# A change to a kernel

A Trainium2 kernel in Tile. Each change is traced through the code before it is run; then its result is given, and at the end why.

## The inputs

From the reference program:

~~~python
D_MODEL = 1024
BATCH = 1
SEQ = 1024
DEPTH = 2
N_EVEN = (DEPTH + 1) // 2
N_ODD = DEPTH // 2
SSD_HEADS = 16
SSD_HEAD_DIM = 64
SSD_INNER = SSD_HEADS * SSD_HEAD_DIM
SSD_GROUPS = 4
SSD_STATE = 128
SSD_CONV = 4
SSD_CONV_PAD = (2, 1)
SSD_CHUNK = 128
SSD_XBC = SSD_INNER + 2 * SSD_GROUPS * SSD_STATE
SC_WIDTH = 1024
SC_CONV = 3
MLA_HEADS = 8
MLA_Q_RANK = 256
MLA_KV_RANK = 128
MLA_NOPE = 64
MLA_ROPE = 32
MLA_V = 64
MLA_WIDTH = MLA_HEADS * MLA_V
ROPE_THETA = 10000.0
ATTN_BLOCK = 128
ATTN_SCALE = (MLA_NOPE + MLA_ROPE) ** -0.5
POOL_WINDOWS = (2, 4, 8, 16)
POOL_GROUP = 128
POOL_WIDTH = POOL_GROUP * len(POOL_WINDOWS)
EPS = 1e-5
ALPHA = (2 * DEPTH) ** 0.25
BETA = (8 * DEPTH) ** -0.25
EVEN_SIZES = (SSD_INNER, SSD_XBC, 2 * SSD_HEADS, SC_WIDTH, SC_WIDTH, SC_WIDTH, SC_WIDTH)
ODD_SIZES = (MLA_Q_RANK, MLA_KV_RANK, MLA_ROPE, MLA_WIDTH, POOL_WIDTH, POOL_WIDTH)
EVEN_PROJ = sum(EVEN_SIZES)
ODD_PROJ = sum(ODD_SIZES)
EVEN_OUT = SSD_INNER + SC_WIDTH
~~~

## The kernel

This version passes the check below. Parts that the changes do not touch are left out, as marked.

~~~python
from contextlib import ExitStack
import numpy as np
import concourse.bass as bass
import concourse.tile as tile
from concourse import mybir
from concourse._compat import with_exitstack
F32 = mybir.dt.float32
F32R = mybir.dt.float32r
I32 = mybir.dt.int32
AF = mybir.ActivationFunctionType
ALU = mybir.AluOpType
AX = mybir.AxisListType
PSUM = bass.MemoryType.PSUM
DRAM = bass.MemoryType.DRAM
P = 128
S = 1024
D = 1024
KD = D // P
HALF = 512
NB = S // P
G = 4
# ... lines 22 to 27 left out
def col_range(key):
    kd = key[0]
    if kd == "X":
        return 1024 + 128 * key[1]
    if kd == "B":
        return 2048 + 128 * key[1]
    if kd == "C":
        return 2560 + 128 * key[1]
    if kd == "br":
        return 3104 + 1024 * key[1] + 128 * key[2]
    raise KeyError(key)
def wtile(inputs, key):
    kd = key[0]
    w0 = np.asarray(inputs["ev_w_in"])[0]
    if kd == "Z":
        t = w0[512 * key[2]:512 * key[2] + 512, 256 * key[1]:256 * key[1] + 256]
        return t.reshape(4, P, 256).transpose(1, 0, 2).reshape(P, 1024)
    if kd == "O":
        return np.asarray(inputs["ev_w_out"])[0][128 * key[1]:128 * key[1] + 128]
    if kd == "I":
        t = np.asarray(inputs["od_w_in"])[0][:, key[1]:key[1] + 128]
    else:
        c = col_range(key)
# ... lines 51 to 63 stand in the diff
    def tile_steps(key):
        return [("fm", key, kk) for kk in range(KD)]
    def to_front(keys):
        n = 0
        while n < len(queue) and queue[n][2] != 0:
            n += 1
        queue[n:n] = [s for key in keys for s in tile_steps(key)]
    def pull(n):
        for _ in range(min(n, len(queue))):
            ops.append(queue.pop(0))
    for key in (("B", 0), ("C", 0), ("X", 0), ("X", 1)):
        queue += tile_steps(key)
# ... lines 76 to 82 stand in the diff
        ops.append(("z0", g))
        pull(FB)
        for c in range(NB):
            ops.append(("p2", g, c))
            ops.append(("z", g, c))
            pull(F2)
            if (g, c) == ROPE_AT:
                ops.append(("rope",))
            if c > 0:
                ops.append(("p2s", g, c - 1))
# ... lines 93 to 117 stand in the diff
    for op in main_plan():
        if op[0] == "z0":
            seq += [("Z", op[1], 0), ("Z", op[1], 1)]
        elif op[0] == "fm" and op[2] == 0:
            seq.append(op[1])
    seq += [("O", kk) for h in range(2) for kk in range(2 * KD)]
    seq += [("I", c) for c in ODD_ORDER]
# ... lines 125 to 131 stand in the diff
def pack(inputs):
    f = lambda n: np.asarray(inputs[n])
    x = f("x")[0]
    w = f("ev_w_in")[0]
    w1 = f("od_w_in")[0]
    tiles = [wtile(inputs, key) for key in weight_index()]
    vec = np.zeros((P, V_N), x.dtype)
    cw = f("ev_conv_w")[0]
    vec[:, V_CONVW:V_CONVW + 64] = cw.reshape(4, 16, P).transpose(2, 1, 0).reshape(P, 64)
    vec[:, V_CONVB:V_CONVB + 16] = f("ev_conv_b")[0].reshape(16, P).T
    vec[:, V_SCW:V_SCW + 24] = f("ev_sc_conv_w")[0].reshape(3, 8, P).transpose(2, 1, 0).reshape(P, 24)
    vec[:, V_NG:V_NG + 8] = f("ev_norm_g")[0].reshape(8, P).T
    vec[:, V_QG:V_QG + 2] = f("od_q_norm_g")[0].reshape(2, P).T
    vec[:, V_KVG:V_KVG + 1] = f("od_kv_norm_g")[0].reshape(1, P).T
    vec[:, V_PS:V_PS + 4] = f("od_pool_scale")[0].reshape(4, P).T
    vec[:32, V_DTB] = f("ev_dt_bias")[0].reshape(32)
    c = np.ascontiguousarray
    ident = np.eye(P, dtype=np.float32)
    up = np.triu(np.ones((P, P), np.float32))
    sgn = up - up.T
    consts = np.concatenate([ident, up, up.T, sgn, ident + np.float32(1)], axis=1)
    inv = np.zeros((4, 16), np.float32)
    for gi, win in enumerate(POOL_W):
        for e in range(16):
            pos = e if e < 8 else S - 16 + e
            lo, hi = max(pos - win // 2, 0), min(pos + win - win // 2, S)
# ... lines 158 to 163 left out
        "wt": c(np.stack(tiles)),
# ... lines 165 to 180 left out
def fl(ap):
    return ap.rearrange("p a b -> p (a b)")
def bc_last(ap, n):
    s = list(ap.shape)
    return ap.unsqueeze(len(s)).broadcast_to(s + [n])
def bc_mid(ap, axis, n):
    s = list(ap.shape)
    return ap.unsqueeze(axis).broadcast_to(s[:axis] + [n] + s[axis:])
class Weights:
# ... lines 190 to 199 stand in the diff
            self.raw[i] = raw
# ... lines 201 to 207 stand in the diff
            hi = self.pool.tile([P, 1024], F32R, name="whi", tag="whi", bufs=3)
            lo = self.pool.tile([P, 1024], F32R, name="wlo", tag="wlo", bufs=3)
            nc.scalar.copy(out=hi, in_=raw)
            nc.vector.tensor_tensor(out=lo, in0=raw, in1=hi.bitcast(F32), op=ALU.subtract)
# ... lines 212 to 217 stand in the diff
        self.split(i + 1 + self.ahead)
        self.used += 1
        return self.out.pop(i)
class K:
    pass
def setup(k):
    nc, tc, ctx, a = k.nc, k.tc, k.ctx, k.a
    k.const = ctx.enter_context(tc.tile_pool(name="const", bufs=1))
    k.big = ctx.enter_context(tc.tile_pool(name="big", bufs=8))
    k.dram = ctx.enter_context(tc.tile_pool(name="dr", bufs=1, space=DRAM))
    cs = k.const.tile([P, 640], F32, name="consts")
    k.ident, k.up, k.lo, k.sgn, k.onei = (cs[:, 128 * i:128 * i + 128] for i in range(5))
    k.vec = k.const.tile([P, V_N], F32, name="vec")
    def load_consts():
        nc.sync.dma_start(out=k.vec, in_=a["vec"])
# ... lines 233 to 236 left out
    k.ssq = k.const.tile([P, NB, G], F32, name="ssq")
    k.pa = ctx.enter_context(tc.tile_pool(name="psa", bufs=2, space=PSUM))
    k.pb = ctx.enter_context(tc.tile_pool(name="psb", bufs=4, space=PSUM))
def big(k, name):
    return k.big.tile([P, 4096], F32R, name=name, tag="big")
def view(t, n):
    return t.rearrange("p (a b) -> p a b", a=n)
# ... lines 244 to 252 left out
def rope_tables(k, tmp):
    nc, a = k.nc, k.a
    V = nc.vector
# ... lines 256 to 262 left out
    V.tensor_copy(out=posf, in_=posi)
    rest = t("ang")
    V.tensor_tensor(out=view(rest, NB), in0=bc_last(posf, 16), in1=bc_mid(invf, 1, NB), op=ALU.mult)
# ... lines 266 to 268 left out
    acc = t("racc")
    def turns(nn, v):
        V.tensor_scalar(out=nn, in0=v, scalar1=float(1.0 / two_pi), scalar2=mag, op0=ALU.mult, op1=ALU.add)
        V.tensor_scalar(out=nn, in0=nn, scalar1=mag, scalar2=None, op0=ALU.subtract)
    nn = t("rnn")
    for i, sh in enumerate((18, 6, None)):
# ... lines 275 to 289 left out
        V.scalar_tensor_tensor(out=ph, in0=nn, scalar=-P1, in1=ph, op0=ALU.mult, op1=ALU.add)
# ... lines 291 to 302 left out
        V.scalar_tensor_tensor(out=acc, in0=nn, scalar=-pc, in1=acc, op0=ALU.mult, op1=ALU.add)
    lim = 3.1415925
    V.tensor_scalar(out=acc, in0=acc, scalar1=lim, scalar2=-lim, op0=ALU.min, op1=ALU.max)
    V.scalar_tensor_tensor(out=nn, in0=acc, scalar=-1.0, in1=acc, op0=ALU.mult, op1=ALU.max)
    V.tensor_scalar(out=nn, in0=nn, scalar1=-1.0, scalar2=float(np.float32(np.pi / 2)), op0=ALU.mult, op1=ALU.add)
    nc.scalar.activation(out=k.sin2[:, :, 16:32], in_=view(acc, NB), func=AF.Sin)
    nc.scalar.activation(out=k.cos2[:, :, 0:16], in_=view(nn, NB), func=AF.Sin)
    V.tensor_copy(out=k.cos2[:, :, 16:32], in_=k.cos2[:, :, 0:16])
    V.tensor_scalar(out=k.sin2[:, :, 0:16], in0=k.sin2[:, :, 16:32], scalar1=-1.0, scalar2=None, op0=ALU.mult)
def mm3(nc, out, shi, slo, mhi, mlo, start, stop):
    nc.tensor.matmul(out, shi, mhi, start=start, stop=False)
    nc.tensor.matmul(out, shi, mlo, start=False, stop=False)
    nc.tensor.matmul(out, slo, mhi, start=False, stop=stop)
def mm6(nc, outs, shi, slo, mhis, mlos, start, stop):
    for out, mhi, mlo in zip(outs, mhis, mlos):
        nc.tensor.matmul(out, shi, mhi, start=start, stop=False)
        nc.tensor.matmul(out, shi, mlo, start=False, stop=False)
    for out, mhi in zip(outs, mhis):
        nc.tensor.matmul(out, slo, mhi, start=False, stop=stop)
def halves(t):
    return [t[:, 0:HALF], t[:, HALF:2 * HALF]]
# ... lines 324 to 328 left out
def dt_chain(k, tp, dtT):
    nc, a, sp = k.nc, k.a, k.dts_pool
    V = nc.vector
# ... lines 332 to 336 left out
    V.tensor_tensor(out=k.dsum, in0=dsk[:, 0:16], in1=dsk[:, 16:32], op=ALU.add)
# ... lines 338 to 343 left out
    X, e, s, s2, p = t("dx"), t("de"), t("dsv"), t("ds2"), t("dp")
    pv = view(pt, NB)
    nc.scalar.copy(out=view(X, NB), in_=pv[:, :, 0:32])
    V.tensor_tensor(out=view(X, NB), in0=pv[:, :, 32:64], in1=view(X, NB), op=ALU.add)
    V.scalar_tensor_tensor(out=e, in0=X, scalar=-1.0, in1=X, op0=ALU.mult, op1=ALU.max)
    nc.scalar.activation(out=e, in_=e, func=AF.Exp, scale=-1.0)
    V.tensor_scalar(out=s, in0=e, scalar1=2.0, scalar2=None, op0=ALU.add)
    V.reciprocal(out=s, in_=s)
    V.tensor_tensor(out=s, in0=s, in1=e, op=ALU.mult)
    V.tensor_tensor(out=s2, in0=s, in1=s, op=ALU.mult)
    V.tensor_scalar(out=p, in0=s2, scalar1=1.0 / 17.0, scalar2=None, op0=ALU.mult)
    for j in range(7, 0, -1):
        V.scalar_tensor_tensor(out=p, in0=p, scalar=1.0 / (2 * j + 1), in1=s2, op0=ALU.add, op1=ALU.mult)
    V.scalar_tensor_tensor(out=p, in0=p, scalar=1.0, in1=s, op0=ALU.add, op1=ALU.mult)
    V.tensor_scalar(out=X, in0=X, scalar1=0.0, scalar2=None, op0=ALU.max)
    dt = t("dt")
    V.scalar_tensor_tensor(out=dt, in0=p, scalar=2.0, in1=X, op0=ALU.mult, op1=ALU.add)
    da = t("da")
    V.scalar_tensor_tensor(out=view(da, NB), in0=view(dt, NB), scalar=-1.0, in1=bc_mid(aexp, 1, NB), op0=ALU.mult, op1=ALU.mult)
# ... lines 363 to 376 left out
    nc.scalar.copy(out=k.cs, in_=cp[:, 0:256])
# ... lines 378 to 380 left out
    V.tensor_tensor(out=dec, in0=cp[:, 256:512], in1=k.cs, op=ALU.subtract)
    nc.scalar.activation(out=dec, in_=dec, func=AF.Exp)
    V.tensor_scalar(out=dt, in0=dt, scalar1=0.25, scalar2=None, op0=ALU.mult)
    V.tensor_tensor(out=k.dw, in0=dec, in1=dt, op=ALU.mult)
    dtv = view(dt, NB)
    V.tensor_scalar(out=dt, in0=dt, scalar1=0.5, scalar2=None, op0=ALU.mult)
    V.tensor_tensor(out=k.dtb, in0=dtv[:, :, 0:16], in1=dtv[:, :, 16:32], op=ALU.add)
    V.tensor_tensor(out=k.dtd, in0=dtv[:, :, 0:16], in1=dtv[:, :, 16:32], op=ALU.subtract)
    k.crow = k.dram.tile([NB, 2, 16 * P], F32, name="crow")
    rowT = big(k, "rowT").bitcast(F32)[:32, 0:NB * P].rearrange("p (c l) -> p c l", c=NB)
    for q in range(2):
        rp = k.pb.tile([P, 512], F32, name="rps", tag="pb")
        for c in range(4):
            nc.tensor.transpose(out=rp[:32, P * c:P * c + P], in_=k.cs[:, 32 * (4 * q + c):32 * (4 * q + c) + 32], identity=k.ident)
        nc.scalar.copy(out=fl(rowT[:, 4 * q:4 * q + 4]), in_=rp[:32])
    nc.sync.dma_start(out=k.crow.rearrange("c d (h l) -> (d h) c l", l=P), in_=rowT)
def split(nc, hi, lo, src, lo_eng, scale=None):
    if scale is None:
        nc.scalar.copy(out=hi, in_=src)
        lo_eng.tensor_tensor(out=lo, in0=src, in1=hi.bitcast(F32), op=ALU.subtract)
    else:
        nc.scalar.mul(out=hi, in_=src, mul=scale)
        nc.vector.scalar_tensor_tensor(out=lo, in0=src, scalar=scale, in1=hi.bitcast(F32), op0=ALU.mult, op1=ALU.subtract)
def layer0_main(k):
    nc, tc, a = k.nc, k.tc, k.a
    V, A, GP, PE = nc.vector, nc.scalar, nc.gpsimd, nc.tensor
    W = k.W
# ... lines 408 to 434 stand in the diff
            W.load(1)
# ... lines 436 to 445 stand in the diff
    k.sin2 = k.const.tile([P, NB, 32], F32, name="sin2")
    tp = cs4 = dw4 = ecs4 = et4 = None
    def op_dt():
        nonlocal tp, cs4, dw4, ecs4, et4
        dt_finish()
        dctx.close()
# ... lines 452 to 458 stand in the diff
        return cvp.tile([P, 512], F32, name=name, tag="cv", bufs=CVB)
    def t1(name, dt=F32):
        return tp.tile([P, 256], dt, name=name, tag="t1", bufs=4)
    groups = [dict() for _ in range(G)]
    def conv_half(ps, idx, dst, h):
        w = lambda j: k.vec[:, V_CONVW + 4 * idx + j:V_CONVW + 4 * idx + j + 1]
        lo = HALF * h
        acc = cv("cacc")
        A.activation(out=acc, in_=ps[:, lo:lo + HALF], func=AF.Identity, bias=k.vec[:, V_CONVB + idx:V_CONVB + idx + 1], scale=w(2))
        for j, sh in ((1, -1), (0, -2), (3, 1)):
            a0 = -sh if h == 0 and sh < 0 else 0
            a1 = HALF - sh if h == 1 and sh > 0 else HALF
            V.scalar_tensor_tensor(out=acc[:, a0:a1], in0=ps[:, lo + a0 + sh:lo + a1 + sh], scalar=w(j), in1=acc[:, a0:a1], op0=ALU.mult, op1=ALU.add)
        th = cv("cth")
        A.activation(out=th, in_=acc, func=AF.Tanh, scale=0.5)
        if dst is None:
            dst = acc
# ... lines 476 to 481 stand in the diff
            g, j = key[1] // 2, key[1] % 2
            st = groups[g]
            if j == 0 and "xfm" not in st:
                st["xfm"] = view(big(k, "xfm").bitcast(F32), 4)
            for h in range(2):
                conv_half(ps, key[1], st["xfm"][:, j, HALF * h:HALF * h + HALF], h)
        elif kd in ("B", "C"):
            g, q = key[1], "BC".index(kd)
            st = groups[g]
            if "xfm" not in st:
                st["xfm"] = view(big(k, "xfm").bitcast(F32), 4)
            if "bc" not in st:
# ... lines 494 to 500 stand in the diff
            hs = [slice(0, HALF), slice(HALF, S)]
            if q == 1:
                br["u"] = t4("bru")
                A.copy(out=br["u"], in_=ps)
# ... lines 505 to 521 stand in the diff
            else:
                for h in range(2):
                    th = cv("brt")
                    A.activation(out=th, in_=ps[:, hs[h]], func=AF.Tanh, scale=0.5)
                    V.scalar_tensor_tensor(out=th, in0=th, scalar=1.0, in1=ps[:, hs[h]], op0=ALU.add, op1=ALU.mult)
                    acc = br["a"][h]
                    GP.tensor_tensor(out=acc, in0=acc, in1=th, op=ALU.mult)
                    nc.sync.dma_start(out=k.ybd[j, :, hs[h]], in_=acc)
    live = {}
    def op_fm(key, kk):
        if kk == 0:
# ... lines 533 to 539 stand in the diff
    def op_z0(g):
        st = groups[g]
        st["zw"] = (W.get(("Z", g, 0)), W.get(("Z", g, 1)))
        zx = big(k, "zx").bitcast(F32)
        st["zs"], st["xtm"] = view(zx[:, 0:2048], NB), view(zx[:, 2048:4096], NB)
        st["hin"] = view(big(k, "hin").bitcast(F32), NB)
    def op_z(g, c):
        st = groups[g]
        h, o = c // 4, (c % 4) * P
# ... lines 549 to 555 stand in the diff
    def s_cols(c):
        return slice(256 if c == NB - 1 else 0, 256 if c == 0 else 512)
    def h_cols(c):
        return slice(256 if c == 0 else 0, 256 if c == NB - 1 else 512)
    def dirs(cols):
        return slice(cols.start // 256, cols.stop // 256)
    def op_p2(g, c):
        st = groups[g]
        g4 = slice(4 * g, 4 * g + 4)
        hin = st["hin"]
        ps = k.pb.tile([P, 512], F32, name="xps", tag="pb")
        for j in range(3):
            PE.transpose(out=ps[:, P * j:P * j + P], in_=st["xfm"][:, j, P * c:P * c + P], identity=k.ident)
        A.copy(out=st["xtm"][:, c, :], in_=ps[:, 0:256])
        bhl = t1("bhl", F32R)
        bh, bl = bhl[:, 0:P], bhl[:, P:256]
        split(nc, bh, bl, ps[:, 256:384], V)
        xd = t2("xd")
# ... lines 574 to 576 left out
        V.tensor_tensor(out=xd.rearrange("p (q h d) -> p q h d", q=2, h=HPG)[:, d], in0=bc_mid(xv, 1, d.stop - d.start), in1=bc_last(dw4[:, c, d, g4], HD), op=ALU.mult)
# ... lines 578 to 580 left out
    def op_p2s(g, c):
        st = groups[g]
# ... lines 583 to 595 left out
    def op_p2b(g):
        st = groups[g]
# ... lines 598 to 603 left out
    def op_p3f(g, c):
        st = groups[g]
        g4 = slice(4 * g, 4 * g + 4)
        blk = slice(P * c, P * c + P)
# ... lines 608 to 612 left out
        hs = slice(512 * g, 512 * g + 512)
# ... lines 614 to 616 left out
        for h in range(HPG):
            hh = 4 * g + h
            sl = slice(P * h, P * h + P)
# ... lines 620 to 622 left out
        V.tensor_tensor(out=E, in0=E, in1=tb, op=ALU.max)
        A.activation(out=E, in_=E, func=AF.Exp, scale=-1.0)
        V.tensor_tensor(out=E, in0=E, in1=Dm, op=ALU.mult)
        cb = tb[:, P:256]
        A.copy(out=cb, in_=cbp[:, P:256])
        V.tensor_tensor(out=cb, in0=cbp[:, 0:P], in1=cb, op=ALU.add)
        V.tensor_tensor(out=cb, in0=cb, in1=k.onei, op=ALU.mult)
        V.tensor_tensor(out=view(E, HPG), in0=view(E, HPG), in1=bc_mid(cb, 1, HPG), op=ALU.mult)
# ... lines 631 to 633 left out
    def op_p3x(g, c):
        st = groups[g]
# ... lines 636 to 639 left out
        xs = t2("xs", F32R)
# ... lines 641 to 644 left out
    def op_p3b(g, c):
        st = groups[g]
        f = st.pop(("f", c))
        g4 = slice(4 * g, 4 * g + 4)
        blk = slice(P * c, P * c + P)
# ... lines 650 to 656 left out
        V.tensor_tensor(out=tov, in0=yov, in1=bc_last(ecs4[:, c, d, g4], HD), op=ALU.mult)
        yd = k.pb.tile([P, 512], F32, name="yd", tag="pb")
        for h in range(HPG):
            sl = slice(P * h, P * h + P)
            PE.matmul(yd[:, sl], f["Mh"][:, sl], f["xs"][:, h].rearrange("p q d -> p (q d)"), start=True, stop=False)
            PE.matmul(yd[:, P * h:P * h + HD], f["Ml"][:, sl], f["xs"][:, h, 0, :], start=False, stop=True)
        ta = t1("ta")
        GP.tensor_tensor(out=view(ta, HPG), in0=view(st["xtm"][:, c, :], HPG), in1=bc_last(k.dsum[:, g4], HD), op=ALU.mult)
        for q in range(d.start, d.stop):
            GP.tensor_tensor(out=ta, in0=to[:, 256 * q:256 * q + 256], in1=ta, op=ALU.add)
        ydv = yd.rearrange("p (h q d) -> p h q d", h=HPG, q=2)
        V.tensor_tensor(out=view(ta, HPG), in0=ydv[:, :, 0, :], in1=view(ta, HPG), op=ALU.add)
        V.tensor_tensor(out=view(ta, HPG), in0=ydv[:, :, 1, :], in1=view(ta, HPG), op=ALU.add)
        yg = t1("yg")
        GP.tensor_tensor(out=yg, in0=ta, in1=st["zs"][:, c, :], op=ALU.mult)
        A.activation(out=ta, in_=yg, func=AF.Square, accum_out=k.ssq[:, c, g:g + 1])
        nc.sync.dma_start(out=k.yad[c, :, 256 * g:256 * g + 256], in_=yg)
    def op_end():
        r = k.const.tile([P, NB], F32, name="rinv")
        V.tensor_reduce(out=r, in_=k.ssq, axis=AX.X, op=ALU.add)
        V.tensor_scalar(out=r, in0=r, scalar1=1.0 / (16 * 1024), scalar2=EPS, op0=ALU.mult, op1=ALU.add)
# ... lines 678 to 701 stand in the diff
        k.nc.vector.scalar_tensor_tensor(out=xr[:, sl], in0=xr[:, sl], scalar=ALPHA, in1=ps[n], op0=ALU.mult, op1=ALU.add)
def row_stats(k, pool, xr, ps=None):
    nc = k.nc
    V = nc.vector
    st6 = pool.tile([P, 2, 6], F32, name="st6", tag="st6", bufs=2)
    for n in range(2):
        sl = slice(HALF * n, HALF * n + HALF)
        if ps is not None:
            V.scalar_tensor_tensor(out=xr[:, sl], in0=xr[:, sl], scalar=ALPHA, in1=ps[n], op0=ALU.mult, op1=ALU.add)
        V.bn_stats(out=st6[:, n, :], in_=xr[:, sl])
    mv = pool.tile([P, 2], F32, name="mv", tag="mv", bufs=2)
    V.bn_aggr(out=mv, in_=st6)
    rs = pool.tile([P, 1], F32, name="rs", tag="rs", bufs=2)
    V.tensor_scalar(out=rs, in0=mv[:, 1:2], scalar1=EPS, scalar2=None, op0=ALU.add)
    nc.gpsimd.tensor_tensor(out=rs, in0=rs, in1=k.neghalf, op=ALU.pow)
    return mv[:, 0:1], rs
def outproj0(k):
    nc, tc, a = k.nc, k.tc, k.a
    V, A, GP, PE = nc.vector, nc.scalar, nc.gpsimd, nc.tensor
    W = k.W
    octx = ExitStack()
    pool = octx.enter_context(tc.tile_pool(name="op0", bufs=1))
# ... lines 724 to 737 stand in the diff
        nm = pool.tile([P, 1], F32, name="nm0", tag="nm0", bufs=2)
        V.tensor_scalar(out=nm, in0=mean, scalar1=-1.0, scalar2=None, op0=ALU.mult)
        A.activation(out=xr, in_=xr, func=AF.Identity, bias=nm)
        A.mul(out=xr, in_=xr, mul=rs)
        GP.tensor_tensor(out=xr, in0=xr, in1=lng, op=ALU.mult)
        GP.tensor_tensor(out=xr, in0=xr, in1=lnb, op=ALU.add)
        nc.sync.dma_start(out=k.x1d[c], in_=xr)
    def ln_t(c, xn):
        h, o = c // 4, (c % 4) * P
        if k.x1hi[h] is None:
            k.x1hi[h] = view(big(k, f"x1hi{h}"), KD)
            k.x1lo[h] = view(big(k, f"x1lo{h}"), KD)
        ps = k.pa.tile([P, 1024], F32, name="lnt2", tag="pa")
        for f in range(KD):
            PE.transpose(out=ps[:, P * f:P * f + P], in_=xn[:, P * f:P * f + P], identity=k.ident)
        split(nc, k.x1hi[h][:, :, o:o + P], k.x1lo[h][:, :, o:o + P], view(ps, KD), V)
    rows = {}
    for h in range(2):
        ps = []
        for c in range(4):
            if c < 2:
                t = k.pa.tile([P, 1024], F32, name="ops", tag="pa")
                ps.append([t[:, 0:HALF], t[:, HALF:D]])
# ... lines 761 to 775 stand in the diff
                    nc.sync.dma_start(out=lnb, in_=a["ln"][1:2, :].partition_broadcast(P))
                if kk in X_AT:
                    c = 4 * h + X_AT.index(kk)
                    rows[c] = t4("h0")
                    nc.sync.dma_start(out=rows[c], in_=a["x"][c])
            if h == 1 and kk == KD:
                tok = layer1_in(k)
        w = [W.get(("O", kk)) for kk in (2 * KD - 2, 2 * KD - 1)]
# ... lines 784 to 791 left out
    layer1_fm(k, tok, lambda c: ln_t(c, rows[c]), octx.close)
def layer1_in(k):
    nc, tc, a = k.nc, k.tc, k.a
    V, A, GP, PE = nc.vector, nc.scalar, nc.gpsimd, nc.tensor
    W = k.W
# ... lines 797 to 799 left out
    for q in range(4):
        raw = W.pool.tile([P, 1024], F32, name="w1raw", tag="wraw", bufs=RAWB)
# ... lines 802 to 805 left out
    st = {}
# ... lines 807 to 811 left out
        ps = k.pb.tile([P, 512], F32, name="tps", tag="pb")
        for kk in range(KD):
            mm3(nc, ps[:, 0:416], k.x1hi[h][:, kk, o:o + P], k.x1lo[h][:, kk, o:o + P], w1h[:, kk, :], w1l[:, kk, :], kk == 0, kk == KD - 1)
        ss = pool.tile([P, 2], F32, name="ss2", tag="ss2", bufs=2)
        A.activation(out=k.qkt[:, c, 0:256], in_=ps[:, 0:256], func=AF.Square, accum_out=ss[:, 0:1])
        A.activation(out=k.qkt[:, c, 256:384], in_=ps[:, 256:384], func=AF.Square, accum_out=ss[:, 1:2])
        V.tensor_scalar(out=ss[:, 0:1], in0=ss[:, 0:1], scalar1=1.0 / 256, scalar2=EPS, op0=ALU.mult, op1=ALU.add)
        V.tensor_scalar(out=ss[:, 1:2], in0=ss[:, 1:2], scalar1=1.0 / 128, scalar2=EPS, op0=ALU.mult, op1=ALU.add)
        GP.tensor_tensor(out=ss, in0=ss, in1=k.neghalf.broadcast_to([P, 2]), op=ALU.pow)
        V.tensor_scalar(out=k.qkt[:, c, 0:256], in0=ps[:, 0:256], scalar1=ss[:, 0:1], scalar2=None, op0=ALU.mult)
        V.tensor_scalar(out=k.qkt[:, c, 256:384], in0=ps[:, 256:384], scalar1=ss[:, 1:2], scalar2=None, op0=ALU.mult)
        m1 = pool.tile([P, 2, 32], F32, name="m1", tag="m1", bufs=2)
        V.tensor_tensor(out=m1[:, 0, :], in0=ps[:, 384:416], in1=k.cos2[:, c, :], op=ALU.mult)
        V.tensor_tensor(out=m1[:, 1, 0:16], in0=ps[:, 400:416], in1=k.sin2[:, c, 0:16], op=ALU.mult)
        V.tensor_tensor(out=m1[:, 1, 16:32], in0=ps[:, 384:400], in1=k.sin2[:, c, 16:32], op=ALU.mult)
        V.tensor_tensor(out=k.krt[:, c, :], in0=m1[:, 0, :], in1=m1[:, 1, :], op=ALU.add)
    return tok
def layer1_fm(k, tok, ln_t, close0):
    nc, tc, a = k.nc, k.tc, k.a
    V, A, GP, PE = nc.vector, nc.scalar, nc.gpsimd, nc.tensor
    W = k.W
    wts, parts_ps = {}, {}
    tiles = [("I", c) for c in ODD_ORDER]
    def mmh(i, h):
        if i not in wts:
            wts[i] = W.get(tiles[i])
        whi, wlo = wts[i]
        wh, wl = view(whi, KD), view(wlo, KD)
        ps = k.pb.tile([P, 512], F32, name="fps", tag="pb")
        for kk in range(KD):
# ... lines 842 to 864 left out
    UP = S + 16
    ups, gds, pool_in = {}, {}, {}
    def evac(i, h):
        ps = parts_ps.pop((i, h))
        sl = slice(HALF * h, HALF * h + HALF)
# ... lines 870 to 884 left out
        A.activation(out=dst, in_=ps, func=AF.Tanh, scale=0.5)
        V.scalar_tensor_tensor(out=dst, in0=dst, scalar=1.0, in1=ps, op0=ALU.add, op1=ALU.mult)
    def pool_chain(gi):
        u = ups[gi]
        cur, lo, hi = u, 0, UP
        sh = 1
        nlev = gi + 1
        for lev in range(nlev):
# ... lines 893 to 900 left out
            cur, lo, hi = nx, nlo, nhi
# ... lines 902 to 910 left out
    def pool_mm(gi):
        ph, pl = pool_in.pop(gi)
        for h in range(2):
            sl = slice(HALF * h, HALF * h + HALF)
# ... lines 915 to 935 left out
def layer1_wu(k):
    nc, tc, a = k.nc, k.tc, k.a
    GP = nc.gpsimd
# ... lines 939 to 945 left out
    for q in range(2):
        raw = k.W.pool.tile([P, 1024], F32, name="uqraw", tag="wraw", bufs=RAWB)
        nc.sync.dma_start(out=raw[:, 0:768], in_=a["wuq"][:, q, :])
        split(nc, uqh[:, q, :], uql[:, q, :], raw[:, 0:768], GP)
    raw = k.W.pool.tile([P, 1024], F32, name="ukraw", tag="wraw", bufs=RAWB)
# ... lines 951 to 956 left out
def layer1_up(k, pool, wu, krope, knope):
    nc = k.nc
    V, A, PE = nc.vector, nc.scalar, nc.tensor
# ... lines 960 to 1013 left out
def attention(k):
    nc, tc, a = k.nc, k.tc, k.a
    V, A, GP, PE = nc.vector, nc.scalar, nc.gpsimd, nc.tensor
# ... lines 1017 to 1023 left out
    def krope(h):
# ... lines 1025 to 1027 left out
        sl = slice(HALF * h, HALF * h + HALF)
# ... lines 1029 to 1031 left out
    def prep(hd):
        qT = pool.tile([96, 2, S], F32R, name="qT", tag="qT", bufs=2)
        for h in range(2):
            sl = slice(HALF * h, HALF * h + HALF)
# ... lines 1036 to 1040 left out
    def knope(hd):
        for h in range(2):
            sl = slice(HALF * h, HALF * h + HALF)
# ... lines 1044 to 1049 left out
    def scores(hd, i):
        qT, kt = qTs[hd], kT[hd % 3]
        ps = k.pa.tile([P, 1024], F32, name="sps", tag="pa")
        blk = slice(P * i, P * i + P)
        for h in range(2):
            sl = slice(HALF * h, HALF * h + HALF)
# ... lines 1056 to 1137 left out
class OutProj1:
# ... lines 1139 to 1146 left out
    def load(self):
        k = self.k
        sq = self.next.pop(0)
        raw = self.pool.tile([P, D], F32, name="woraw", tag="woraw", bufs=WOB)
        k.nc.sync.dma_start(out=raw, in_=k.a["wo1"][:, 4 * sq[0] + sq[1], :])
        self.raws.append((sq, raw))
    def split(self):
        k = self.k
        (s, q), raw = self.raws.pop(0)
        if s not in self.wo:
            self.wo[s] = [view(big(k, f"wo{s}{x}"), 4) for x in "hl"]
        h, l = self.wo[s]
        split(k.nc, h[:, q, :], l[:, q, :], raw, k.nc.gpsimd if s == 1 and q % 2 < WOG else k.nc.vector)
    def part(self, c, s):
        k, nc = self.k, self.k.nc
        blk = slice(P * c, P * c + P)
        y = self.pool.tile([P, 2, 4, P], F32R, name="yhl", tag="yhl", bufs=2)
        src = k.yd if s == 1 else k.zs
# ... lines 1165 to 1172 left out
        wh, wl = self.wo[s]
# ... lines 1174 to 1177 left out
    def run(self, out):
        k, nc, tc, a = self.k, self.k.nc, self.k.tc, self.k.a
        V, GP = nc.vector, nc.gpsimd
        with tc.tile_pool(name="op1", bufs=1) as pool:
# ... lines 1182 to 1190 left out
            for c in range(NB):
                blk = slice(P * c, P * c + P)
# ... lines 1193 to 1198 left out
                hs = [slice(0, HALF), slice(HALF, D)]
# ... lines 1200 to 1206 left out
def build(ctx, tc, a, out):
# ... lines 1208 to 1211 left out
    k.W = Weights(k, k.wctx.enter_context(tc.tile_pool(name="w0", bufs=2)))
# ... lines 1213 to 1221 left out
def kernel(**inputs):
# ... lines 1223 to 1227 left out
    for name in NAMES:
        arr = np.ascontiguousarray(arrays[name])
        feeds[f"in_{name}_dram"] = arr
        args.append(nc.dram_tensor(f"in_{name}_dram", arr.shape, mybir.dt.from_np(arr.dtype), kind="ExternalInput").ap())
    args.append(nc.dram_tensor("out_0_dram", (S, D), F32, kind="ExternalOutput").ap())
# ... lines 1233 to 1236 left out
~~~

## The check

Each version is built for the chip and then run in the instruction-level simulator with its race detector on. The run must end, and the outputs must be finite and agree with the reference within bounds. A version can fail by a data race, a semaphore race, a deadlock, NaN or inf, wrong values, a read of memory that it has not written, or a refusal by the build. The simulator fills memory that was never written with NaN and refuses most reads of bytes that still belong to an earlier tile. Tile gives a tile its slot at its first write; tiles of one tag take their slots in the order in which the code first writes them, while other ready work may be reordered; a deadlock over slots is found when the kernel is built.

## Change 1, to the kernel above

~~~diff
--- before.py
+++ after.py
@@ -51,13 +51,15 @@
         t = w0[:, c:c + 128]
     return t.reshape(KD, P, P).transpose(1, 0, 2).reshape(P, 1024)
 BR_ORDER = (1, 2, 0, 3)
-F2, F3, FB, FT, FC = 0, 7, 6, 4, 4
+F2, F3, FB, FC = 0, 4, 6, 6
+J0 = 3
 ROPE_AT = (2, 2)
 L1_ORDER = "t0 l2 t1 l3 t2 l4 t3 l5 m0 l6 m1 l7".split()
-YB_AT = (0, 1, 3, 4, 6, 7, 9, 10)
+YB_AT = (0, 1, 2, 3, 4, 5, 6, 7)
+YA_O = (8, 9, 10, 11)
 X_AT = (10, 11, 12, 13)
 WOB, WOI, WOG, PI, NV, LA = 2, 3, 1, 1, 0, 2
-T4B, T2B, CVB, RAWB = 1, 10, 3, 2
+T4B, T2B, CVB, RAWB = 1, 10, 3, 4
 def main_plan():
     ops = []
     queue = []
@@ -76,7 +78,7 @@
     pull(8)
     ops.append(("dt",))
     pull(len(queue))
-    for j in range(8):
+    for j in range(J0):
         for q in BR_ORDER:
             queue += tile_steps(("br", q, j))
     for g in range(G):
@@ -93,25 +95,45 @@
         ops.append(("p2s", g, NB - 1))
         ops.append(("p2b", g))
         if g + 1 < G:
-            to_front([("X", 2 * g + 2), ("X", 2 * g + 3)])
+            to_front([("X", 2 * g + 2), ("X", 2 * g + 3), ("B", g + 1), ("C", g + 1)])
         ops.append(("p3f", g, 0))
         pull(FC)
         for c in range(NB):
             ops.append(("p3x", g, c))
             if c + 1 < NB:
                 ops.append(("p3f", g, c + 1))
+            if g == G - 1 and c == 2:
+                ops.append(("tp", 0))
+            if g == G - 1 and c == NB - 1:
+                ops.append(("tp", 1))
             pull(F3)
             ops.append(("p3b", g, c))
-        if g + 1 < G:
-            to_front([("B", g + 1), ("C", g + 1)])
-            while any(s[1][0] in ("B", "C", "X") for s in queue):
-                pull(1)
+        while any(s[1][0] in ("B", "C", "X") for s in queue):
+            pull(1)
     ops.append(("end",))
-    for c in range(NB):
-        pull(FT)
+    ops.append(("tp", 2))
+    pull(4)
+    ops.append(("tp", 3))
+    pull(4)
+    ops += [("sw", 0, i) for i in range(SW_N)]
+    pull(len(queue))
+    ops.append(("sw", 1, 0))
+    for n in range(NP):
+        for i in range(7):
+            ops.append(("sp", n, i))
+            if n + 1 < NP and 0 < i + 1 < SW_N:
+                ops.append(("sw", n + 1, i + 1))
+        if n + 2 < NP:
+            ops.append(("sw", n + 2, 0))
+        if n in YA_P:
+            ops.append(("ya", YA_P.index(n)))
+    for c in range(len(YA_P), 4):
         ops.append(("ya", c))
-    pull(len(queue))
     return ops
+SW_N = 6
+YA_P = (1, 2)
+PAIRS = [p for j in range(J0, 8) for p in ((("br", 1, j), ("br", 2, j)), (("br", 3, j), ("br", 0, j)))]
+NP = len(PAIRS)
 ODD_ORDER = [c for j in range(4) for c in (928 + 128 * j, 1440 + 128 * j)] + [416 + 128 * j for j in range(4)]
 def weight_seq():
     seq = []
@@ -125,7 +147,7 @@
     return seq
 def weight_index():
     idx = {}
-    for key in weight_seq():
+    for key in weight_seq() + [key for p in PAIRS for key in p]:
         idx.setdefault(key, len(idx))
     return idx
 V_CONVW, V_CONVB, V_SCW, V_NG, V_QG, V_KVG, V_PS, V_DTB, V_N = 0, 64, 80, 104, 112, 114, 115, 119, 120
@@ -190,10 +212,11 @@
     def __init__(self, k, pool, ahead=1):
         self.k, self.pool, self.ahead = k, pool, ahead
         self.seq, self.idx = weight_seq(), weight_index()
+        self.limit = self.seq.index(("O", 0))
         self.loaded = self.done = self.used = 0
         self.raw, self.out = {}, {}
     def load(self, upto):
-        while self.loaded < min(upto, len(self.seq)):
+        while self.loaded < min(upto, self.limit):
             i = self.loaded
             raw = self.pool.tile([P, 1024], F32, name="wraw", tag="wraw", bufs=RAWB)
             self.last = self.k.nc.sync.dma_start(out=raw, in_=self.k.a["wt"][self.idx[self.seq[i]]]).ins
@@ -201,7 +224,7 @@
             self.loaded += 1
     def split(self, upto):
         nc = self.k.nc
-        while self.done < min(upto, len(self.seq)):
+        while self.done < min(upto, self.limit):
             i = self.done
             self.load(i + 1)
             raw = self.raw.pop(i)
@@ -212,6 +235,9 @@
             self.out[i] = (hi, lo)
             self.done += 1
             self.load(i + 2)
+    def release(self):
+        self.limit = len(self.seq)
+        self.split(self.used + 1 + self.ahead)
     def get(self, key):
         i = self.used
         assert self.seq[i] == key, (self.seq[i], key)
@@ -408,27 +434,29 @@
     k.x1d = k.dram.tile([NB, P, D], F32, name="x1d")
     k.yad = k.dram.tile([NB, P, D], F32, name="yad")
     k.ybd = k.dram.tile([NB, P, S], F32, name="ybd")
-    sctx = ExitStack()
+    bctx, sctx = ExitStack(), ExitStack()
+    cvp = bctx.enter_context(tc.tile_pool(name="cvp", bufs=1))
     k.dts_pool = sctx.enter_context(tc.tile_pool(name="dts", bufs=1))
-    cvp = sctx.enter_context(tc.tile_pool(name="cvp", bufs=1))
     dctx = ExitStack()
     dtp = dctx.enter_context(tc.tile_pool(name="dtt", bufs=1))
     wdt = dtp.tile([P, 256], F32, name="dtraw")
     nc.sync.dma_start(out=wdt, in_=a["wdt"].rearrange("p k f -> p (k f)"))
-    xhi = [view(big(k, f"xhi{h}"), KD) for h in range(2)]
-    xlo = [view(big(k, f"xlo{h}"), KD) for h in range(2)]
+    xs = [[big(k, f"x{h}{q}").rearrange("p (s a t) -> p s a t", s=2, a=4) for q in range(2)] for h in range(2)]
+    def xhl(h, kk):
+        t = xs[h][kk // 4]
+        return t[:, 0, kk % 4, :], t[:, 1, kk % 4, :]
     whl = dtp.tile([P, KD, 64], F32R, name="dthl")
     split(nc, whl[:, :, 0:32], whl[:, :, 32:64], view(wdt, KD), V)
     ps = k.pa.tile([P, 1024], F32, name="dtg", tag="pa")
     for kk in range(KD):
-        raw = dtp.tile([P, 2, HALF], F32, name="xraw", tag="xraw", bufs=4)
+        raw = view(W.pool.tile([P, 1024], F32, name="xraw", tag="wraw", bufs=RAWB), 2)
         if kk == 0:
             for h in range(2):
                 nc.sync.dma_start(out=raw[:, h, :], in_=a["xT"][h, :, kk, :])
         else:
             nc.sync.dma_start(out=raw, in_=a["xT"][:, :, kk, :].rearrange("h p t -> p h t"))
         for h in range(2):
-            split(nc, xhi[h][:, kk, :], xlo[h][:, kk, :], raw[:, h, :], V)
+            split(nc, *xhl(h, kk), raw[:, h, :], V)
         if kk == 1:
             k.load_consts()
         if kk == 5:
@@ -436,10 +464,10 @@
         for h in range(2):
             sl = slice(HALF * h, HALF * h + HALF)
             if kk > 0:
-                PE.matmul(ps[:32, sl], whl[:, kk, 0:32], xlo[h][:, kk, :], start=False, stop=False)
-            PE.matmul(ps[:64, sl], whl[:, kk, :], xhi[h][:, kk, :], start=kk == 0, stop=kk == KD - 1)
+                PE.matmul(ps[:32, sl], whl[:, kk, 0:32], xhl(h, kk)[1], start=False, stop=False)
+            PE.matmul(ps[:64, sl], whl[:, kk, :], xhl(h, kk)[0], start=kk == 0, stop=kk == KD - 1)
             if kk == 0:
-                PE.matmul(ps[:32, sl], whl[:, kk, 0:32], xlo[h][:, kk, :], start=False, stop=False)
+                PE.matmul(ps[:32, sl], whl[:, kk, 0:32], xhl(h, kk)[1], start=False, stop=False)
     W.split(1)
     dt_finish = dt_path(k, dtp, ps)
     k.cos2 = k.const.tile([P, NB, 32], F32, name="cos2")
@@ -452,7 +480,7 @@
         tp = sctx.enter_context(tc.tile_pool(name="ssdt", bufs=1))
         cs4, dw4, ecs4, et4 = (t.rearrange("p (c d h) -> p c d h", c=NB, d=2) for t in (k.cs, k.dw, k.ecs, k.etot))
     def t4(name):
-        return tp.tile([P, S], F32, name=name, tag="t4", bufs=T4B)
+        return cvp.tile([P, S], F32, name=name, tag="t4", bufs=T4B)
     def t2(name, dt=F32):
         return tp.tile([P, 512], dt, name=name, tag="t2", bufs=T2B)
     def cv(name):
@@ -476,6 +504,19 @@
         V.scalar_tensor_tensor(out=dst, in0=th, scalar=1.0, in1=acc, op0=ALU.add, op1=ALU.mult)
         return dst
     br = {}
+    def br_conv(u, j):
+        hs = [slice(0, HALF), slice(HALF, S)]
+        w = lambda i: k.vec[:, V_SCW + 3 * j + i:V_SCW + 3 * j + i + 1]
+        br["a"] = []
+        for h in range(2):
+            acc = cvp.tile([P, 512], F32, name="bra", tag="bra", bufs=2)
+            A.mul(out=acc, in_=u[:, hs[h]], mul=w(1))
+            for i, sh in ((0, -1), (2, 1)):
+                a0 = 1 if h == 0 and sh < 0 else 0
+                a1 = HALF - 1 if h == 1 and sh > 0 else HALF
+                lo = HALF * h + sh
+                V.scalar_tensor_tensor(out=acc[:, a0:a1], in0=u[:, lo + a0:lo + a1], scalar=w(i), in1=acc[:, a0:a1], op0=ALU.mult, op1=ALU.add)
+            br["a"].append(acc)
     def fm_finish(key, ps):
         kd = key[0]
         if kd == "X":
@@ -494,7 +535,7 @@
                 st["bc"] = view(big(k, "bc"), 4)
             for h in range(2):
                 sl = slice(HALF * h, HALF * h + HALF)
-                v = conv_half(ps, 8 + 4 * q + g, st["xfm"][:, 2, sl] if q == 0 else None, h)
+                v = conv_half(ps, 8 + 4 * q + g, st["xfm"][:, 2 + q, sl], h)
                 split(nc, st["bc"][:, 2 * q, sl], st["bc"][:, 2 * q + 1, sl], v, V)
         else:
             q, j = key[1], key[2]
@@ -505,17 +546,7 @@
             elif q == 2:
                 u = br["u"]
                 V.tensor_tensor(out=u, in0=ps, in1=u, op=ALU.mult)
-                w = lambda i: k.vec[:, V_SCW + 3 * j + i:V_SCW + 3 * j + i + 1]
-                br["a"] = []
-                for h in range(2):
-                    acc = tp.tile([P, 512], F32, name="bra", tag="bra", bufs=2)
-                    A.mul(out=acc, in_=u[:, hs[h]], mul=w(1))
-                    for i, sh in ((0, -1), (2, 1)):
-                        a0 = 1 if h == 0 and sh < 0 else 0
-                        a1 = HALF - 1 if h == 1 and sh > 0 else HALF
-                        lo = HALF * h + sh
-                        V.scalar_tensor_tensor(out=acc[:, a0:a1], in0=u[:, lo + a0:lo + a1], scalar=w(i), in1=acc[:, a0:a1], op0=ALU.mult, op1=ALU.add)
-                    br["a"].append(acc)
+                br_conv(u, j)
             elif q == 0:
                 for h in range(2):
                     V.tensor_tensor(out=br["a"][h], in0=ps[:, hs[h]], in1=br["a"][h], op=ALU.mult)
@@ -533,7 +564,7 @@
             live[key] = (W.get(key), k.pa.tile([P, 1024], F32, name="gps", tag="pa"))
         (whi, wlo), ps = live[key]
         wh, wl = view(whi, KD), view(wlo, KD)
-        mm6(nc, halves(ps), wh[:, kk, :], wl[:, kk, :], [t[:, kk, :] for t in xhi], [t[:, kk, :] for t in xlo], kk == 0, kk == KD - 1)
+        mm6(nc, halves(ps), wh[:, kk, :], wl[:, kk, :], *zip(*(xhl(h, kk) for h in range(2))), kk == 0, kk == KD - 1)
         if kk == KD - 1:
             del live[key]
             fm_finish(key, ps)
@@ -549,7 +580,7 @@
         ps = k.pb.tile([P, 512], F32, name="zps", tag="pb")[:, 0:256]
         for kk in range(KD):
             wh, wl = st["zw"][kk // 4]
-            mm3(nc, ps, xhi[h][:, kk, o:o + P], xlo[h][:, kk, o:o + P], view(wh, 4)[:, kk % 4, :], view(wl, 4)[:, kk % 4, :], kk == 0, kk == KD - 1)
+            mm3(nc, ps, *(t[:, o:o + P] for t in xhl(h, kk)), view(wh, 4)[:, kk % 4, :], view(wl, 4)[:, kk % 4, :], kk == 0, kk == KD - 1)
         zt = t1("zt")
         A.activation(out=zt, in_=ps, func=AF.Tanh, scale=0.5)
         V.scalar_tensor_tensor(out=st["zs"][:, c, :], in0=zt, scalar=1.0, in1=ps, op0=ALU.add, op1=ALU.mult)
@@ -678,24 +709,143 @@
         GP.tensor_tensor(out=r, in0=r, in1=k.neghalf.broadcast_to([P, NB]), op=ALU.pow)
         V.tensor_scalar(out=r, in0=r, scalar1=0.25, scalar2=None, op0=ALU.mult)
         k.rinv = r
-        k.ahi = [view(big(k, f"ahi{h}"), KD) for h in range(2)]
-        k.alo = [view(big(k, f"alo{h}"), KD) for h in range(2)]
+        sctx.close()
+        k.w2 = bctx.enter_context(tc.tile_pool(name="w2", bufs=1))
+    T = {}
+    def op_tp(kk):
+        ra, rb = (W.pool.tile([P, 1024], F32, name="xtraw", tag="wraw", bufs=RAWB) for _ in range(2))
+        for r, q in ((ra, kk), (rb, kk + 4)):
+            nc.sync.dma_start(out=view(r, 2), in_=a["xT"][:, :, q, :].rearrange("h p t -> p h t"))
+        a0, a1, b0, b1 = ra[:, 0:HALF], ra[:, HALF:S], rb[:, 0:HALF], rb[:, HALF:S]
+        for o, p, q in ((a0, a1, a0), (a1, b1, a1), (b1, b1, a0), (b0, b0, b1)):
+            V.tensor_tensor(out=o, in0=p, in1=q, op=ALU.subtract)
+        t = big(k, "xT4").rearrange("p (s a t) -> p s a t", s=2, a=4)
+        for i, r in ((0, ra), (2, rb)):
+            split(nc, t[:, 0, i:i + 2, :], t[:, 1, i:i + 2, :], view(r, 2), V)
+        T[kk] = t
+    sp = [dict() for _ in PAIRS]
+    def op_sw(n, i):
+        st = sp[n]
+        if i == 0:
+            st["r"] = []
+            for key in PAIRS[n]:
+                r = W.pool.tile([P, 1024], F32, name="sraw", tag="wraw", bufs=RAWB)
+                nc.sync.dma_start(out=r, in_=a["wt"][W.idx[key]])
+                st["r"].append(r)
+            return
+        r1, r2 = st["r"]
+        h1, h2 = halves(r1), halves(r2)
+        def wsplit(pool, tags, r):
+            hi, lo = (pool.tile([P, 1024], F32R, name=t, tag=t, bufs=b) for t, b in tags)
+            split(nc, hi, lo, r, V)
+            return list(zip(halves(hi), halves(lo)))
+        if i == 1:
+            st["L11"], st["L12"] = wsplit(W.pool, (("whi", 3), ("wlo", 3)), r1)
+        elif i == 2:
+            t = k.w2.tile([P, HALF], F32, name="s3t", tag="s3t", bufs=1)
+            GP.tensor_tensor(out=t, in0=h1[0], in1=h2[0], op=ALU.subtract)
+            s3 = k.w2.tile([P, 2, HALF], F32R, name="s3", tag="s3", bufs=2)
+            split(nc, s3[:, 0], s3[:, 1], t, V)
+            st["S3"] = (s3[:, 0], s3[:, 1])
+        elif i == 3:
+            GP.tensor_tensor(out=h2[0], in0=h2[0], in1=h2[1], op=ALU.add)
+            st["S1"], st["L22"] = wsplit(W.pool, (("whi", 3), ("wlo", 3)), r2)
+        elif i == 4:
+            V.tensor_tensor(out=h1[0], in0=h2[0], in1=h1[0], op=ALU.subtract)
+            V.tensor_tensor(out=h1[1], in0=h1[1], in1=h1[0], op=ALU.subtract)
+        else:
+            st["S2"], st["S4"] = wsplit(k.w2, (("b4h", 2), ("b4l", 2)), r1)
+    def snap(ps):
+        t = k.w2.tile([P, HALF], F32, name="snap", tag="snap", bufs=3)
+        A.copy(out=t, in_=ps)
+        return t
+    def comb(out, ps, t):
+        V.tensor_tensor(out=out, in0=ps, in1=t, op=ALU.add)
+    def silu2(h, src):
+        th = cv("brt")
+        A.activation(out=th, in_=src, func=AF.Tanh, scale=0.5)
+        V.scalar_tensor_tensor(out=th, in0=th, scalar=1.0, in1=src, op0=ALU.add, op1=ALU.mult)
+        br["th", h] = th
+    def gate(h, j):
+        acc = br["a"][h]
+        GP.tensor_tensor(out=acc, in0=acc, in1=br.pop(("th", h)), op=ALU.mult)
+        nc.sync.dma_start(out=k.ybd[j, :, HALF * h:HALF * h + HALF], in_=acc)
+    PRODS = (("L11", 0, "A"), ("L12", 1, "B"), ("S2", "T2", "A"), ("S3", "T3", "D"), ("S1", "T1", "A"), ("L22", "T4", "D"), ("S4", 3, "A"))
+    TI = {"T1": 0, "T3": 1, "T4": 2, "T2": 3}
+    def op_sp(n, i):
+        st = sp[n]
+        left, right, bank = PRODS[i]
+        if bank not in st:
+            st[bank] = k.pb.tile([P, 512], F32, name="s" + bank, tag="pb")
+            fresh = True
+        else:
+            fresh = False
+        ps = st[bank]
+        wh, wl = (view(t, 4) for t in st.pop(left))
+        for kk in range(4):
+            if right in TI:
+                mh, ml = T[kk][:, 0, TI[right], :], T[kk][:, 1, TI[right], :]
+            else:
+                mh, ml = xhl(right // 2, 4 * (right % 2) + kk)
+            for m, (s_, x_) in enumerate(((wh, mh), (wh, ml), (wl, mh))):
+                PE.matmul(ps, s_[:, kk, :], x_, start=fresh and kk == 0 and m == 0, stop=kk == 3 and m == 2, skip_group_check=True)
+        first, j = PAIRS[n][0][1] == 1, PAIRS[n][0][2]
+        lo, hi = slice(0, HALF), slice(HALF, S)
+        if i == 0:
+            st["p1"] = snap(ps)
+            if first:
+                br["u"] = t4("bru")
+        elif i == 1:
+            c = br["u"][:, lo] if first else cv("c11")
+            comb(c, ps, st.pop("p1"))
+            if not first:
+                silu2(0, c)
+        elif i == 2:
+            st["v"] = snap(ps)
+        elif i == 3:
+            st["d7"] = snap(ps)
+        elif i == 4:
+            if first:
+                comb(br["u"][:, hi], ps, st.pop("d7"))
+            else:
+                c = cv("c22")
+                comb(c, ps, st.pop("d7"))
+                GP.tensor_tensor(out=br["a"][1], in0=c, in1=br["a"][1], op=ALU.mult)
+        elif i == 5:
+            c = cv("c21")
+            comb(c, ps, st.pop("v"))
+            if first:
+                GP.tensor_tensor(out=br["u"][:, lo], in0=c, in1=br["u"][:, lo], op=ALU.mult)
+            else:
+                GP.tensor_tensor(out=br["a"][0], in0=c, in1=br["a"][0], op=ALU.mult)
+                gate(0, j)
+        elif first:
+            V.tensor_tensor(out=br["u"][:, hi], in0=ps, in1=br["u"][:, hi], op=ALU.mult)
+            br_conv(br["u"], j)
+        else:
+            silu2(1, ps)
+            gate(1, j)
+        if n == NP - 1 and i == 0:
+            W.release()
+    k.ay = {}
     def op_ya(c):
-        h, o = c // 4, (c % 4) * P
-        for q in range(2):
-            y = t2("yab")
-            nc.sync.dma_start(out=y, in_=k.yad[c, :, HALF * q:HALF * q + HALF])
-            V.tensor_scalar(out=y, in0=y, scalar1=k.rinv[:, c:c + 1], scalar2=None, op0=ALU.mult)
-            ps = k.pb.tile([P, 512], F32, name="yat", tag="pb")
-            for f in range(4):
-                PE.transpose(out=ps[:, P * f:P * f + P], in_=y[:, P * f:P * f + P], identity=k.ident)
-            t = cv("yas")
-            V.tensor_tensor(out=view(t, 4), in0=view(ps, 4), in1=bc_last(k.vec[:, V_NG + 4 * q:V_NG + 4 * q + 4], P), op=ALU.mult)
-            split(nc, k.ahi[h][:, 4 * q:4 * q + 4, o:o + P], k.alo[h][:, 4 * q:4 * q + 4, o:o + P], view(t, 4), V)
-    table = {"fm": op_fm, "z0": op_z0, "z": op_z, "p2": op_p2, "p2s": op_p2s, "p2b": op_p2b, "p3f": op_p3f, "p3x": op_p3x, "p3b": op_p3b, "dt": op_dt, "rope": lambda: rope_tables(k, t2), "end": op_end, "ya": op_ya}
+        if c // 2 not in k.ay:
+            k.ay[c // 2] = big(k, f"ay{c // 2}").rearrange("p (s a t) -> p s a t", s=2, a=KD)
+        o = (c % 2) * P
+        t = k.ay[c // 2]
+        y = W.pool.tile([P, S], F32, name="yab", tag="wraw", bufs=RAWB)
+        nc.sync.dma_start(out=y, in_=k.yad[c])
+        A.mul(out=y, in_=y, mul=k.rinv[:, c:c + 1])
+        ps = k.pa.tile([P, 1024], F32, name="yat", tag="pa")
+        for f in range(KD):
+            PE.transpose(out=ps[:, P * f:P * f + P], in_=y[:, P * f:P * f + P], identity=k.ident)
+        V.tensor_tensor(out=view(y, KD), in0=view(ps, KD), in1=bc_last(k.vec[:, V_NG:V_NG + KD], P), op=ALU.mult)
+        split(nc, t[:, 0, :, o:o + P], t[:, 1, :, o:o + P], view(y, KD), V)
+    k.op_ya = op_ya
+    table = {"fm": op_fm, "z0": op_z0, "z": op_z, "p2": op_p2, "p2s": op_p2s, "p2b": op_p2b, "p3f": op_p3f, "p3x": op_p3x, "p3b": op_p3b, "dt": op_dt, "rope": lambda: rope_tables(k, t2), "end": op_end, "ya": op_ya, "tp": op_tp, "sw": op_sw, "sp": op_sp}
     for op in main_plan():
         table[op[0]](*op[1:])
-    sctx.close()
+    bctx.close()
 def row_add(k, xr, ps):
     for n in range(2):
         sl = slice(HALF * n, HALF * n + HALF)
@@ -724,14 +874,21 @@
     lng = pool.tile([P, D], F32, name="lng")
     lnb = pool.tile([P, D], F32, name="lnb")
     t4 = lambda nm: pool.tile([P, D], F32, name=nm, tag="t4", bufs=8)
-    bhi = [view(big(k, f"bhi{h}"), KD) for h in range(2)]
-    blo = [view(big(k, f"blo{h}"), KD) for h in range(2)]
-    yh, yl = (k.ahi, bhi), (k.alo, blo)
+    by = {}
+    def yhl(kk, c):
+        if kk < KD:
+            t, o = k.ay[c // 2], (c % 2) * P
+            return t[:, 0, kk, o:o + P], t[:, 1, kk, o:o + P]
+        t, o = by[c // 4, (kk - KD) // 4], (c % 4) * P
+        return t[:, 0, kk % 4, o:o + P], t[:, 1, kk % 4, o:o + P]
     def yb_load(j):
         raw = W.pool.tile([P, D], F32, name="ybr", tag="wraw", bufs=RAWB)
         nc.sync.dma_start(out=raw, in_=k.ybd[j])
         for h in range(2):
-            split(nc, bhi[h][:, j, :], blo[h][:, j, :], raw[:, HALF * h:HALF * h + HALF], V, scale=0.5)
+            if (h, j // 4) not in by:
+                by[h, j // 4] = big(k, f"by{h}{j // 4}").rearrange("p (s a t) -> p s a t", s=2, a=4)
+            t = by[h, j // 4]
+            split(nc, t[:, 0, j % 4, :], t[:, 1, j % 4, :], raw[:, HALF * h:HALF * h + HALF], V, scale=0.5)
     k.x1hi, k.x1lo = [None, None], [None, None]
     def ln_rows(c, xr):
         mean, rs = row_stats(k, pool, xr)
@@ -761,15 +918,15 @@
             else:
                 ps.append([k.pb.tile([P, 512], F32, name="ops", tag="pb") for _ in range(2)])
         def gemm(kk, c, w):
-            yhh, yll = yh[kk // KD][h], yl[kk // KD][h]
-            blk = slice(P * c, P * c + P)
-            mm6(nc, ps[c], yhh[:, kk % KD, blk], yll[:, kk % KD, blk], halves(w[0]), halves(w[1]), kk == 0, kk == 2 * KD - 1)
+            mm6(nc, ps[c], *yhl(kk, 4 * h + c), halves(w[0]), halves(w[1]), kk == 0, kk == 2 * KD - 1)
         for kk in range(2 * KD - 2):
             w = W.get(("O", kk))
             for c in range(4):
                 gemm(kk, c, w)
             if h == 0 and kk in YB_AT:
                 yb_load(YB_AT.index(kk))
+            if h == 0 and kk in YA_O:
+                k.op_ya(4 + YA_O.index(kk))
             with tc.issue_after(W.last):
                 if h == 0 and kk == KD + 3:
                     nc.sync.dma_start(out=lng, in_=a["ln"][0:1, :].partition_broadcast(P))
~~~

### Trace

1. Hunks in order.
- Constants: `F3`, `FC`, `J0 = 3`, `YB_AT = (0..7)`, `YA_O = (8, 9, 10, 11)`, `RAWB` 2 to 4 (tag `wraw`).
- Plan: B/C tiles pulled forward; new ops `tp`, `sw`, `sp`; `ya` for c = 0..3 only, two after pairs 1 and 2, two after the last pair.
- `weight_index` gains the `PAIRS` keys.
- `Weights`: `limit` stops at `("O", 0)` until `release()`.
- `layer0_main`: x held as four `big` tiles with hi and lo packed; xraw moves to `wraw`; `cvp` moves to `bctx`; t4 and bra move to `cvp`.
- C conv now writes `xfm[:, 3]`.
- `op_end` closes `sctx` and opens pool w2; `op_tp`, `op_sw`, `op_sp` are new; `op_ya` uses `W.pool` for y (tag `wraw`), `k.pa` for yat (tag `pa`) and `big` for ay.
- `outproj0`: `by` tiles, `yhl`, and `k.op_ya(4 + ...)` inside the h = 0 GEMM loop.

2. x packing. `big` is [P, 4096], viewed as s=2, a=4, t=512; 2*4*512 = 4096. `xhl(h, kk)` picks tile kk // 4 and slot kk % 4, so all 16 (h, kk) pairs have their own bytes, written by `split(nc, *xhl(h, kk), ...)` before the GEMMs. The xfm view has four rows of 1024, so row 3 for C is in range, and B uses row 2, which `op_p2` transposes. Closed.

3. Do the pair products compute the right matrix? Write the weight matrix of key 1 as contraction halves a=h1[0], b=h1[1], and key 2 as c=h2[0], d=h2[1]. X has x0..x3 = X11, X21, X12, X22. `op_tp`: a0=X11, a1=X12, b0=X21, b1=X22. The subtractions give a0 := X12-X11 (T1), a1 := X22-X12 (T3), b1 := X22-T1 (T2), b0 := X21-T2 (T4, negated from the usual form). The split puts T1, T3, T4, T2 at 0..3, matching `TI`. Weights: S3=a-c, S1=c+d, S2=S1-a, S4=b-S2. These are the Winograd forms. Bank A holds aX11 then +S2T2, +S1T1, +S4X22; bank D holds S3T3 then +L22T4; B holds bX21. C11 = aX11+bX21; C22 = (aX11+S2T2+S1T1)+S3T3; C21 = v+S3T3+dT4; C12 = A+S4X22. All match. A bank is started once with `fresh`, and each has its own pb tile, so no second group clears its bits. `op_sw` step 4 overwrites r1's halves after L11 and L12 were split in step 1, and Tile orders that. Closed.

4. Slots of `big` (8) in the pair phase: x takes 4, T takes 4. T0 is emitted at g=3, c=2, when all of group 3's `op_p2` are traced, so xfm can go; T1..T3 take slots freed when group 3 ends. Then `op_ya(0)` at n=1 wants ay0 while 8 are held. Does that block the pairs? Its y and that of `op_ya(1)` hold 2 of 4 `wraw` slots until pair 9 has released xs[0][0] (its last reader is `right` 0 in `("L11", 0, "A")`). The remaining 2 slots serve `sraw`: r1 and r2 of pair n+1 are last read by `op_sw(n+1, 5)` and `op_sw(n+1, 4)`, traced beside `op_sp(n, 4)` and `op_sp(n, 3)`, before `sw(n + 2, 0)`. Two slots suffice. The products use `pb`, not `pa`, so yat does not block them. Closed.

5. `release()` comes at pair 9, product 0, after all `op_sw` steps of pair 9 (traced during pair 8). O0 and O1 take `whi` slots behind L11 and L22, which free as pair 9 proceeds. No circle here.

6. `outproj0`, h=0. PSUM: `for c in range(4)`: c<2 takes `k.pa.tile(... tag="pa")`, the others two `pb` tiles each. `k.pa` has bufs=2 and `k.pb` bufs=4, so both tags are full from kk=0. `gemm` sets start at kk == 0 and stop at `kk == 2 * KD - 1`, so the two `pa` tiles stay live until the matmuls of O15 and the evacuation after them.

7. At kk=8 `k.op_ya(4)` runs inside that loop. Its y is first written by a DMA, which needs a `wraw` slot; then `ps = k.pa.tile([P, 1024], F32, name="yat", tag="pa")` is first written by `PE.transpose`. Can yat get a slot? Both `pa` slots belong to ops tiles of c=0 and c=1 until after kk=15, so the transpose cannot issue. This alone is not a deadlock: later matmuls that are ready may be scheduled past it. The question is whether those can all become ready.

8. What y holds. y is read by the transposes, then rewritten by `V.tensor_tensor(out=view(y, KD), in0=view(ps, KD) ...)` and read by the split, so its `wraw` slot stays held until yat has a slot. kk=8, 9, 10, 11 make four such y tiles, and `RAWB` is 4.

9. Weight loads around them, with `ahead=1`. `get` of O11 calls `split(i + 1 + ahead)`, which splits through O12 and loads through O13 by `self.load(i + 2)`. Then the fourth y is traced. `get` of O12 splits O13 and loads O14, and O14's raw is a `wraw` tile first written after the four y. The order within the tag is y4, O12, y5, O13 and so on up to y7, then O14. Raw weights O11..O13 are split and give their slots back, so the slots fill with y4..y7. O14 then needs one y to go.

10. The circle: O14's load waits for y4's slot; y4 waits for its transposes into yat; yat waits for a `pa` slot; the `pa` slots wait for the h=0 matmuls with O14 and O15; those wait for O14's load. Could a deeper lookahead avoid it? The constructor call printed is `Weights(k, ...)` with the default 1; if unseen code set it to `LA` = 2, O14 would be loaded before y7 but O15 after it, and O15 is needed in the same group, so the circle remains. The evacuation lines are left out, but no evacuation can precede the matmul with stop at kk=15.

11. Does a reordering escape it? Tiles of one tag are first written in code order, so O14 cannot overtake y7, and yat cannot take a slot from a live tile. Every schedule meets the circle.

12. Remaining places. `yb_load` at kk 0..7 writes `by` rows before kk=8..15 read them, at the same j. `big` in outproj0: ay0..ay3 and four `by` tiles make 8, and x and T are dead by then. The x1 tiles for h=0 can use ay0, ay1 and by0* slots. The `vec` and `rinv` reads are of const tiles. Space in SBUF cannot be totalled from what is printed.

13. Forecast: the pair algebra and its slots hold. The certain fault is the slot circle between tags `wraw` and `pa` in the h=0 half of `outproj0`, which should be found when the kernel is built, before any value is computed.

Verdict before the run: it deadlocks (chance of passing: 5 in 100).

### Result

The version deadlocked.

~~~text
DeadlockException: Deadlock detected!
Tile yat_7757 (needed by I-7758, InstMatmult from kernel.py::841) is waiting for a slot of tag 'pa' of pool 'psa' (bufs=2); all of that tag's slots are held by ops_7431, ops_7432.
Tile wraw_7915 (needed by I-7916, InstDMACopy from kernel.py::222) is waiting for a slot of tag 'wraw' (without tag= or offset=, a tile's tag is its name) of pool 'w0' (bufs=4); all of that tag's slots are held by yab_7754, yab_7799, yab_7845, yab_7892.
If the tiles on a line above must be live at the same time, raise bufs= for their tag or give some of them another tag.
  line 1390, in kernel: with tile.TileContext(nc, schedule_with_timeline_sim=True) as tc:
~~~

## Trying a fix

Steps 6 to 10 found it. `yat_7757` is the tile of step 7, shut out by `ops_7431` and `ops_7432`; the four `yab` tiles in `wraw` are step 8's, and `wraw_7915` is the weight load of step 10. The transposes must run while no `ops` tile is live.

~~~diff
--- before.py
+++ after.py
@@ -57,5 +57,4 @@
 L1_ORDER = "t0 l2 t1 l3 t2 l4 t3 l5 m0 l6 m1 l7".split()
 YB_AT = (0, 1, 2, 3, 4, 5, 6, 7)
-YA_O = (8, 9, 10, 11)
 X_AT = (10, 11, 12, 13)
 WOB, WOI, WOG, PI, NV, LA = 2, 3, 1, 1, 0, 2
@@ -128,5 +127,5 @@
         if n in YA_P:
             ops.append(("ya", YA_P.index(n)))
-    for c in range(len(YA_P), 4):
+    for c in range(len(YA_P), NB):
         ops.append(("ya", c))
     return ops
@@ -842,5 +841,4 @@
         V.tensor_tensor(out=view(y, KD), in0=view(ps, KD), in1=bc_last(k.vec[:, V_NG:V_NG + KD], P), op=ALU.mult)
         split(nc, t[:, 0, :, o:o + P], t[:, 1, :, o:o + P], view(y, KD), V)
-    k.op_ya = op_ya
     table = {"fm": op_fm, "z0": op_z0, "z": op_z, "p2": op_p2, "p2s": op_p2s, "p2b": op_p2b, "p3f": op_p3f, "p3x": op_p3x, "p3b": op_p3b, "dt": op_dt, "rope": lambda: rope_tables(k, t2), "end": op_end, "ya": op_ya, "tp": op_tp, "sw": op_sw, "sp": op_sp}
     for op in main_plan():
@@ -926,6 +924,4 @@
             if h == 0 and kk in YB_AT:
                 yb_load(YB_AT.index(kk))
-            if h == 0 and kk in YA_O:
-                k.op_ya(4 + YA_O.index(kk))
             with tc.issue_after(W.last):
                 if h == 0 and kk == KD + 3:
~~~

All eight `ya` ops now precede the first `ops` tile, so each `yat` gets a `pa` slot and its y returns its `wraw` slot; at most one raw weight waits beside them. Once the pairs end, x and T leave `big`, and ay0..ay3 with four `by` tiles make exactly 8. The build had already scheduled beyond the pairs. Left-out tail lines, the SBUF total and numerical bounds of the pair products remain the risks. Chance of passing: 77 in 100.

The patched version passed the check.

The run, which was not on a chip, confirms that the build, the race checks and the values hold, the pair products included. The patch cures the fault. It gives up the placement of rows 4 to 7 among half 0's matmuls; before half 1's first `gemm` may be another place, but no run shown tries it. "At most one raw weight waits" holds only after pair 9's first two products: until then O1's raw tile can wait too, for the `whi` slot that holds L11 and L12. The cause's "while no `ops` tile is live" asks too much: one free `pa` slot is enough for a `yat`.

## Why change 1 failed

A slot stays held while its tile still has accesses to come, and tiles of one tag are first written in code order. Here `outproj0` asks for `yat` while its own accumulators fill tag `pa` until `kk == 2 * KD - 1`, and the stalled y tiles fill the tag of the weight loads that those accumulators need. The original kernel ran all `op_ya` before `outproj0`, with `yat` in `pb`.

On a chip. The build stops while the instructions are being ordered, so no program exists and nothing reaches a chip.

The trace in hindsight. Steps 6 to 8, 10 and 11 decided it and hold.

Step 9 is false in "y4, O12, y5, O13 and so on up to y7, then O14". The get of O8 already loads O10 and that of O9 loads O11, so the tag order is y4, O11, y5, O12, y6, O13, y7, O14. The circle is unchanged.

Step 4 is false in "wants ay0 while 8 are held": `PRODS` has no right operand 2, so no product reads `xs[1][0]`, and its last printed readers come before the pairs. Its slot is free for ay0, so the y tiles of `op_ya(0)` and `op_ya(1)`, which share ay0, need not hold `wraw` slots until pair 9. The step's conclusion is unaffected.

Step 5 is false in two details. `op_sw(9, 0)` is traced at the end of pair 7's iteration, and only its later steps during pair 8. With three `whi` slots, O0 follows the tile of S1 and L22 of pair 8, and only O1 waits for a tile of pair 9, the one of L11 and L12. There is still no circle: the code of steps 4 and 5 is the same in the patched version, which builds and runs.

The lookahead doubt in step 10 did not matter. Its evacuation lines are left out, but the stop flag bounds them.

To carry over. When a helper that takes a PSUM slot and a staging slot is moved into an accumulation loop, check whether that loop's open accumulators already fill the PSUM tag. Then count whether the helper's stalled staging tiles can fill the tag that the loop's own weight loads use.
